# A change to a kernel

A Trainium2 kernel in raw Bass. Each change is traced through the code before it is run; then its result is given, and at the end why.

## The inputs

From the reference program:

~~~python
D_MODEL = 1024
BATCH = 1
SEQ = 256
DEPTH = 2
N_EVEN = (DEPTH + 1) // 2
N_ODD = DEPTH // 2
D_FF = 2816
N_MOD = 9
EPS = 1e-6
ATT_HEADS = 4
ATT_QK_DIM = 64
ATT_V_DIM = 2 * ATT_QK_DIM
QK_COLS = ATT_HEADS * 2 * ATT_QK_DIM
ATT_WIDTH = ATT_HEADS * ATT_V_DIM
Q_BLOCK = 128
POOL_WINDOWS = (2, 4, 8, 16)
POOL_GROUPS = len(POOL_WINDOWS)
POOL_WIDTH = D_MODEL // 2
POOL_GROUP_DIM = POOL_WIDTH // POOL_GROUPS
AB_IN_WIDTH = 2 * QK_COLS + ATT_WIDTH + POOL_WIDTH
MIX_WIDTH = ATT_WIDTH + POOL_WIDTH
CONV_WIDTH = D_MODEL
CONV_K = 3
DEPTH_2 = 1
ROPE_THETA = 500000.0
NORM_EPS = 1e-6
MLA_HEADS = 8
MLA_NOPE = 64
MLA_ROPE = 32
MLA_V = 64
KV_LORA = 4 * MLA_V
Q_LORA = 3 * KV_LORA
ATTN_Q_BLOCK = 128
MOBA_HEADS = 8
MOBA_HD = 64
MOBA_ROT = MOBA_HD // 4
MOBA_BLOCK = 256
MOBA_TOPK = 3
MOBA_Q_CHUNK = 32
N_GROUPS = 4
EXPERTS_PER_GROUP = 8
N_EXPERTS = N_GROUPS * EXPERTS_PER_GROUP
EXPERT_TOPK = 2
EXPERT_FF = 256
EXPERT_BLOCK = 256
IN_WIDTH = sum(IN_SPLITS)
def setup_inputs(seed=0):
    out = dict(first_inputs(seed))
    for name, value in second_inputs(seed + 1).items():
        if name != "x":
            out[name + "_2"] = value
    return out
def setup_inputs(seed=0):
    import zlib
    import numpy as np
    out = dict(_drawn_inputs(seed))
    spreads = {}
    factors = {'qk_norm_g': 3.026,
     'lambda_q1': 8.0,
     'attn_norm_2': 8.0,
     'q_norm_2': 8.0,
     'kv_norm_2': 8.0,
     'ffn_norm_2': 4.344,
     'b_router_group_2': 7.728,
     'b_router_expert_2': 8.0,
     'final_norm_2': 2.805}
    for name, (base, spread) in spreads.items():
        noise = np.random.default_rng([zlib.crc32(name.encode()), seed]).standard_normal(out[name].shape)
        drawn = base * np.exp(spread * noise) if base else spread * noise
        out[name] = jnp.asarray(drawn.astype(out[name].dtype))
    for name, factor in factors.items():
        out[name] = (out[name] * factor).astype(out[name].dtype)
    return out
~~~

## The kernel

This version passes the check below. Parts that the changes do not touch are left out, as marked.

~~~python
from contextlib import ExitStack
import numpy as np
import concourse.bass as bass
from concourse import mybir
F32 = mybir.dt.float32
F32R = mybir.dt.float32r
ALU = mybir.AluOpType
ACT = mybir.ActivationFunctionType
AX_X = mybir.AxisListType.X
P = 128
T = 256
D = 1024
# ... lines 13 to 57 left out
def constants():
    parts, at = [], {}
    def put(name, a):
        a = np.asarray(a, np.float32)
        full = np.zeros((P, a.shape[1]), np.float32)
# ... lines 63 to 69 left out
    moba = np.zeros((P, P))
# ... lines 71 to 75 left out
    mla = np.zeros((P, MLA_ROPE))
# ... lines 77 to 87 left out
    c, s = np.ones((P, T)), np.zeros((P, T))
# ... lines 89 to 94 left out
    c, s = np.ones((P, T)), np.zeros((P, T))
# ... lines 96 to 106 left out
ROWS = {}
# ... lines 108 to 113 left out
def build(nc, a, const_dram, out):
# ... lines 115 to 118 left out
    with ctx:
# ... lines 120 to 126 left out
        def sem(name):
            if name not in sem_of:
                sem_of[name] = ctx.enter_context(nc.semaphore(name))
            return sem_of[name]
# ... lines 131 to 152 left out
        zeros = sb("zeros", [P, P], F32R)
# ... lines 154 to 169 left out
        def col(name, k=0, n=1):
            o, _ = ROWS[name]
# ... lines 172 to 213 left out
        ps = ctx.enter_context(nc.psum_tensor("ps", [P, 8, 512], F32))
# ... lines 215 to 277 left out
        def _(sp):
# ... lines 279 to 298 left out
            o, _ = ROWS["lam"]
# ... lines 300 to 418 left out
        def _(pool):
# ... lines 420 to 425 left out
            pool.memset(zeros[:, :].bitcast(F32), 0.0).then_inc(sem("zeros_ready"), 1)
# ... lines 427 to 432 left out
            for g, w in enumerate((2, 4, 8, 16)):
                h = w // 2
                link(pool.tensor_tensor(dst[:, g:4, 16:PADT], src[:, g:4, 16:PADT], src[:, g:4, 16 - h:PADT - h], ALU.add))
                o, _ = const_at["inv_count"]
# ... lines 437 to 448 left out
        def _(pe):
            wait = Tally(pe)
            freed = {}
            def own(bank):
                if bank in freed:
                    pe.wait_ge(*freed.pop(bank))
# ... lines 455 to 460 left out
                pe.matmul(o, wh, xl, start=False, stop=False, skip_group_check=shared)
                return pe.matmul(o, wl, xh, start=False, stop=stop, skip_group_check=shared)
            turn = [0, 0, 0]
            def slot_ready(s):
                turn[s] += 1
                pe.wait_ge(split[s], turn[s])
            def feature_major(s, outs, nk, m, xh, xl, k0_=0, step=None, ready=None):
                cols = widths[s][turn[s] - 1] // nk
                wh = whi[s][:, 0:nk * cols].rearrange("p (k n) -> p k n", k=nk)
                wl = wlo[s][:, 0:nk * cols].rearrange("p (k n) -> p k n", k=nk)
                for n, o in enumerate(outs):
                    c = slice(n * (step or m), n * (step or m) + m)
                    for j in range(nk):
                        k = j
                        if ready and n == 0:
                            ready(j)
                        mm = three(o, wh[:, k, c], wl[:, k, c], xh[:, k0_ + k, :], xl[:, k0_ + k, :], j == 0, j == nk - 1)
                mm.then_inc(used[s], 1)
            def first_two():
                def product(s, k, m):
                    c = slice(k * 2 * P + m * P, k * 2 * P + (m + 1) * P)
                    return three(ps[:, s, m * T:(m + 1) * T], whi[s][:, c], wlo[s][:, c], hhi[:, k, :], hlo[:, k, :],
                                 k == 0, k == KT - 1)
                for k in range(KT):
                    wait("h_ready")
                    for s in range(2):
                        product(s, k, 0)
                for s in range(2):
                    for k in range(KT):
                        mm = product(s, k, 1)
                    mm.then_inc(used[s], 1)
            def first_units(freed_by):
                for s in range(2):
                    slot_ready(s)
                    own(s)
                first_two()
                for s in range(2):
                    frees(s, freed_by[s])
            def bank_pair(b, m=P):
                return [ps[0:m, b, 0:T], ps[0:m, b, T:2 * T]]
            def one_tile(s, n, o, xh=hhi, xl=hlo):
                for k in range(KT):
                    c = slice(k * 2 * P + n * P, k * 2 * P + (n + 1) * P)
                    mm = three(o, whi[s][:, c], wlo[s][:, c], xh[:, k, :], xl[:, k, :], k == 0, k == KT - 1)
                return mm
            def linear(stage, u, freed_by=None, xh=hhi, xl=hlo, ready=None, b=None):
                s, b = u % 3, u % 2 if b is None else b
                slot_ready(s)
                own(b)
                feature_major(s, bank_pair(b), KT, P, xh, xl, ready=ready)
                if freed_by:
                    frees(b, freed_by)
            def token_major(stage, u, freed_by):
                s, b = u % 3, u % 2
                slot_ready(s)
                own(b)
                wh = whi[s][:, :].rearrange("p (k n) -> p k n", k=KT)
                wl = wlo[s][:, :].rearrange("p (k n) -> p k n", k=KT)
                for t in range(2):
                    tt = slice(t * P, t * P + P)
                    for k in range(KT):
                        o = ps[:, b, t * T:(t + 1) * T]
                        pe.matmul(o, hhi[:, k, tt], wh[:, k, :], start=(k == 0), stop=False)
                        pe.matmul(o, hhi[:, k, tt], wl[:, k, :], start=False, stop=False)
                        mm = pe.matmul(o, hlo[:, k, tt], wh[:, k, :], start=False, stop=(k == KT - 1))
                mm.then_inc(used[s], 1)
                frees(b, freed_by)
            wait("x_landed", 16)
            wait("const_landed", 16)
            for k in range(KT):
                for t in range(2):
                    mm = pe.transpose(ps[:, 2 + k // 2, (k % 2) * T + t * P:(k % 2) * T + (t + 1) * P],
                                      xin[:, t, k * P:(k + 1) * P], ident)
                if k % 2:
                    mm.then_inc(sem("xT_ready"), 1)
            wait("rows_landed", 16 * 17)
            pe.transpose(ps[:, 7, 0:NROWS], vrows[0:NROWS, :], ident[0:NROWS, 0:NROWS])
            for l in range(2):
                mm = pe.transpose(ps[:, 7, P + 72 * l:P + 72 * l + 72], brows[:, l, :], ident[0:72, 0:72])
            mm.then_inc(sem("vcols_ready"), 1)
# ... lines 541 to 547 stand in the diff
                for k in range(KT):
                    if k % 2 == 0:
                        wait("sq_ready")
# ... lines 551 to 556 stand in the diff
                if r == 0:
                    if not isinstance(v_before, int) or v_before > 0:
                        pe.wait_ge(sem("mod_ready"), v_before)
                for kk in range(2):
                    k = 2 * r + kk
                    for j in range(4):
                        mm = pe.matmul(ps[32 * j:32 * j + 32, 6, 0:T], cact[:, k:k + 1].to_broadcast([P, 32]),
                                       ada_raw[:, i, kk * D + j * T:kk * D + (j + 1) * T],
                                       start=(k == 0), stop=(k == KT - 1))
                mm.then_inc(ada_used[i], 1)
            def ada_turn(v):
                pe.wait_ge(sem("adarow_ready"), v + 1)
                for b in range(2):
                    mm = pe.transpose(ps[:, 6, T + b * P:T + (b + 1) * P], adarow[:, b * P:(b + 1) * P], ident)
                mm.then_inc(sem("adacol_ready"), 1)
                if isinstance(v, int):
                    freed[6] = (sem("mod_ready"), v + 1)
            def ada_reduce(v, n):
                pe.wait_ge(ada_used[1], v * 2 + 2)
                pe.wait_ge(sem("mod_ready"), v)
                for j in range(4):
                    mm = pe.matmul(ps[32 * j:32 * j + 32, 6, 0:T], ones[:, 0:32], adasum[:, j * T:(j + 1) * T],
                                   start=True, stop=True)
                mm.then_inc(sem("ada_reduced"), 1)
            def ada_half(v, half):
                for r in (2 * half, 2 * half + 1):
                    ada_quarter(r, 2 * v + half, v)
            def ada_vector(v):
                ada_half(v, 0)
                ada_half(v, 1)
            wait("cact_ready")
            ada_half(0, 0)
            pe.wait_ge(sem("lam_exp"), 1)
            norm_sums()
            ada_half(0, 1)
            ada_turn(0)
            ada_vector(1)
            ada_turn(1)
            def chunked(stage, layer_v=None, nv=5):
                b0, ch, count = first[stage], chunk0[stage], NCH
                def gate(c):
                    pe.wait_ge(split[0], c + b0[0] + 1)
                    if not (isinstance(c, int) and c + ch == 0):
                        pe.wait_ge(sem("silu_done"), c + ch)
                    halves(0, ps[:, 0, :])
                def up(c):
                    pe.wait_ge(split[1], c + b0[1] + 1)
                    if not (isinstance(c, int) and c + ch == 0):
                        pe.wait_ge(sem("hid_done"), c + ch)
                    halves(1, ps[:, 1, :])
                def halves(s, o):
                    wh = whi[s][:, :].rearrange("p (k n) -> p k n", k=KT)
                    wl = wlo[s][:, :].rearrange("p (k n) -> p k n", k=KT)
                    for m in range(2):
                        for k in range(KT):
                            mm = three(o[:, m * T:(m + 1) * T], wh[:, k, m * P:(m + 1) * P], wl[:, k, m * P:(m + 1) * P],
                                       hhi[:, k, :], hlo[:, k, :], k == 0, k == KT - 1)
                    mm.then_inc(used[s], 1)
                def down(c, parity, last=False):
                    if last:
                        wait("last_split")
                    else:
                        pe.wait_ge(split[2], c + b0[2] + 1)
                    pe.wait_ge(sem("hid_split"), c + ch + 1)
                    wh = whi[2][:, :].rearrange("p (k n) -> p k n", k=2)
                    wl = wlo[2][:, :].rearrange("p (k n) -> p k n", k=2)
                    for m in range(KT):
                        if last and m == 4:
                            pe.wait_ge(split[2], c + b0[2] + 1)
                        o = ps[:, 2 + m // 2, (m % 2) * T:(m % 2 + 1) * T]
                        for k in range(2):
                            mm = three(o, wh[:, k, m * P:(m + 1) * P], wl[:, k, m * P:(m + 1) * P],
                                       hidhi[parity][:, k, :], hidlo[parity][:, k, :], False, last and k == 1, shared=True)
                        if last and m in (1, 3, 5):
                            mm.then_inc(sem("out_pair"), 1)
                        if m == 3 and not last:
                            mm.then_inc(sem("down_half"), 1)
                    mm.then_inc(used[2], 1)
                for o in range(16):
                    pe.matmul(ps[:, 2 + o // 4, (o % 4) * P:(o % 4 + 1) * P], zeros[:, :], zeros[:, :], start=True, stop=True)
                pe.wait_ge(split[0], b0[0] + 1)
                if ch:
                    pe.wait_ge(sem("silu_done"), ch)
                pe.wait_ge(split[1], b0[1] + 1)
                if ch:
                    pe.wait_ge(sem("hid_done"), ch)
                first_two()
                def pair(i, v=None):
                    for half in range(2):
                        c = i * 2 + half
                        gate(c + 1)
                        up(c + 1)
                        if v is not None and half:
                            ada_reduce(v, i + weighed[stage])
                        down(c, half)
                    if v is not None:
                        ada_turn(v)
                pairs = (count - 1) // 2
                if layer_v is None:
                    nv = 0
                else:
                    with pe.Fori(0, nv) as i:
                        pair(i, i + layer_v)
                if nv < pairs:
                    with pe.Fori(nv, pairs) as i:
                        pair(i)
                down(count - 1, (count - 1) % 2, last=True)
                for s in range(3):
                    turn[s] = b0[s] + count
            wait("zeros_ready")
            chunked("ffn0", 2)
            def square_sums(weights, i, b, n=2 * T, start=True, stop=True, o=0):
                own(b)
                return pe.matmul(ps[:, b, o:o + n], weights, sq[:, i, 0:n], start=start, stop=stop)
            def qk_sums(i):
                wait("sq_done")
                square_sums(c_("halves"), i % 2, 7).then_inc(sem("stat_ready"), 1)
                frees(7, "stat_read")
            def scores(i, q, k):
                b = 2 + i % 4
                own(b)
                pe.matmul(ps[:, b, 0:P], q[:, 0:P], k[:, 0:P], start=True, stop=True)
                pe.matmul(ps[:, b, P:3 * P], q[:, P:2 * P], k[:, 0:2 * P], start=True, stop=True).then_inc(sem("scores_ready"), 1)
                frees(b, "exp_done")
            def probs_turn(e):
                own(7)
                wait("probs_ready")
                for j in range(3):
                    mm = pe.transpose(ps[:, 7, j * P:(j + 1) * P], exps[:, e, j * P:(j + 1) * P], ident)
                mm.then_inc(sem("turned"), 1)
                frees(7, "probsT_ready")
            def values(i, o, v):
                wait("probsT_ready")
                p = probsT[:, i % 2, :]
                pe.matmul(o, v[0], p[:, 0:T], start=True, stop=False)
                return pe.matmul(o[:, P:T], v[1], p[:, T:3 * P], start=False, stop=True)
            def diff_scores(h):
# ... lines 694 to 700 stand in the diff
                    linear("mix0", u, "sq_done" if u < 4 else "pool_in_ready")
                elif u < 2:
                    pass
                else:
                    token_major("mix0", u, "v_ready")
                if u in (2, 3):
                    ada_half(7, u - 2)
                if u == 4:
                    ada_turn(7)
                if u in (5, 7):
                    ada_half(8, (u - 5) // 2)
                if 1 <= u <= 4:
                    qk_sums(u - 1)
                if u == 6:
                    wait("qk_ready", 4)
                    diff_scores(0)
            wait("v_ready", 2)
            for h in range(5):
                if h < 3:
                    diff_scores(h + 1)
                if h == 0:
                    ada_turn(8)
                if h < 4:
                    probs_turn((2 * h) % 4)
                if h == 4:
                    own(2)
                    wait("o_read")
                    square_sums(ones, 0, 2).then_inc(sem("stat_ready"), 1)
                    frees(2, "stat_read")
                if h:
                    g = h - 1
                    if g % 2 == 0:
                        own(6)
                    mm = values(g, ps[:, 6, (g % 2) * T:(g % 2 + 1) * T], [v0[:, t, g * P:(g + 1) * P] for t in range(2)])
                    if g % 2:
                        mm.then_inc(sem("o_ready"), 1)
                        frees(6, "o_read")
                if h == 3:
                    wait("pooled")
                    wait("small_landed", 16 * 8)
                    for j in range(2):
                        own(j)
                        for g in range(2):
                            mm = pe.matmul(ps[:, j, g * T:(g + 1) * T], poolw[:, 2 * j + g, :], pool_d[:, 2 * j + g, :], start=True, stop=True)
                        mm.then_inc(sem("pool_out"), 1)
                        frees(j, "pool_read")
            def open_bank(b):
                own(b)
                for o in range(4):
                    pe.matmul(ps[:, b, o * P:(o + 1) * P], zeros[:, :], zeros[:, :], start=True, stop=True)
            def output_part(s, b, k, xh, xl, last=False):
                for m in range(2):
                    c = slice(k * 2 * P + m * P, k * 2 * P + (m + 1) * P)
                    mm = three(ps[:, b, m * T:(m + 1) * T], whi[s][:, c], wlo[s][:, c], xh[:, k, :], xl[:, k, :],
                               False, last, shared=True)
                if last:
                    mm.then_inc(used[s], 1)
            for s, b in ((2, 0), (0, 1)):
                open_bank(b)
                slot_ready(s)
                for k in range(4, 8):
                    if b == 0 and k % 2 == 0:
                        wait("mix_split")
                    output_part(s, b, k, mhi, mlo)
                if b == 0:
                    own(3)
                    wait("o_read")
                    square_sums(ones, 1, 3).then_inc(sem("stat_ready"), 1)
                    frees(3, "stat_read")
            for s, b in ((2, 0), (0, 1)):
                for k in range(4):
                    if b == 0 and k % 2 == 0:
                        wait("mix_split")
                    output_part(s, b, k, mhi, mlo, last=(k == 3))
                frees(b, "x_ready")
            for u in (10, 11):
                linear("mix0", u, "x_ready", mhi, mlo)
# ... lines 778 to 795 stand in the diff
                wait("rope_in")
                if r == 0:
                    mm = pe.matmul(ps[64:96, b, 0:T], c_("swap_mla", slice(64, 96)), krope[64:96, :], start=True, stop=True)
                elif r < 5:
                    src = q0[:, 2 * (r - 1):2 * r, :] if r < 3 else k0[:, 2 * (r - 3):2 * (r - 2), :]
                    mm = pe.matmul(ps[:, b, :], c_("swap_moba"), src, start=True, stop=True)
                else:
                    mm = pe.matmul(ps[64:96, b, :], c_("swap_mla", slice(64, 96)), qA[64:96, 2 * (r - 5):2 * (r - 4), :],
                                   start=True, stop=True)
                mm.then_inc(sem("rope_swapped"), 1)
                frees(b, "rope_read")
            def latent_sums(j):
                wait("sq_done")
                b = 7 if j < 3 else 6
                if j in (0, 3):
                    own(b)
                for n in range(2):
                    mm = pe.matmul(ps[:, b, 0:T], ones, sq[:, j % 2, n * T:(n + 1) * T],
                                   start=(j in (0, 3) and n == 0), stop=(j >= 2 and n == 1))
                mm.then_inc(sem("sums_done"), 1)
                if j >= 2:
                    frees(b, "stat_read")
            first_units(("sq_done", "sq_done"))
            for u in range(4):
                if u > 1:
                    linear("blk2", u, "sq_done")
                if u:
                    latent_sums(u - 1)
            slot_ready(1)
            own(0)
            feature_major(1, [ps[0:MLA_Q, 0, 0:T]], KT, MLA_Q, hhi, hlo)
            frees(0, "rope_in")
            latent_sums(3)
            linear("blk2", 5, "rope_in")
            rope(0)
            for u in range(6, 9):
                linear("blk2", u, "rope_in")
                rope(u - 5)
            token_major("blk2", 9, "v_ready")
            rope(4)
            token_major("blk2", 10, "v_ready")
            slot_ready(2)
            wait("latent_split", 2)
            wh = whi[2][:, :].rearrange("p (k h n) -> p k h n", k=2, h=MLA_H)
            wl = wlo[2][:, :].rearrange("p (k h n) -> p k h n", k=2, h=MLA_H)
            for h in range(MLA_H):
                for k in range(2):
                    three(ps[:, 2 + h // 2, (h % 2) * T:(h % 2 + 1) * T], wh[:, k, h, :], wl[:, k, h, :],
                          mhi[:, 6 + k, :], mlo[:, 6 + k, :], k == 0, k == 1)
            for t in range(2):
                own(t)
                tt = slice(t * P, t * P + P)
                for k in range(2):
                    pe.matmul(ps[:, t, :], mhi[:, 6 + k, tt], wh[:, k, :, 64:], start=(k == 0), stop=False)
                    pe.matmul(ps[:, t, :], mhi[:, 6 + k, tt], wl[:, k, :, 64:], start=False, stop=False)
                    mm = pe.matmul(ps[:, t, :], mlo[:, 6 + k, tt], wh[:, k, :, 64:], start=False, stop=(k == 1))
                frees(t, "ukv_v_read")
            mm.then_inc(used[2], 1)
            for u in UQ_UNITS:
                s, b = u % 3, u % 2
                slot_ready(s)
                own(b)
                feature_major(s, bank_pair(b, MLA_Q), QL // P, MLA_Q, mhi, mlo)
                frees(b, "rope_in")
                if u > UQ_UNITS[0]:
                    rope(5 + u - UQ_UNITS[0] - 1)
            rope(8)
            wait("ukv_k_read", 1)
            wait("v_ready", 2)
            wait("roped", 5)
            def head(i):
                if i < MOBA_H:
                    r = slice(64 * (i % 2), 64 * (i % 2) + 64)
                    scores(i, q0[r, i // 2, :], k0[r, i // 2, :])
                else:
                    if i == MOBA_H:
                        wait("roped", 4)
                    scores(i, qA[0:MLA_Q, i - 8, :], kA[0:MLA_Q, i - 8, :])
            head(0)
            head(1)
            for i in range(17):
                if i + 2 < 16:
                    head(i + 2)
                if i < 16:
                    u, n = 16 + i // 2, i % 2
                    if n == 0:
                        slot_ready(u % 3)
                        own(u % 2)
# ... lines 884 to 888 left out
                if i:
                    h = i - 1
                    if h % 2 == 0:
                        own(6)
# ... lines 893 to 899 left out
            for j in range(2):
                for which in range(2):
# ... lines 902 to 905 left out
                    own(b)
                    own(b + 1)
# ... lines 908 to 923 left out
            norm_sums()
            own(7)
            pe.matmul(ps[0:NG + NE, 7, 0:T], brout[:, :], ones[0:1, 0:1].to_broadcast([1, T]), start=True, stop=False)
# ... lines 927 to 1056 left out
            norm_sums()
# ... lines 1058 to 1064 left out
        def _(act):
# ... lines 1066 to 1092 left out
                act.activation(root[:, o:o + n], ps[:, b, 0:n], ACT.Sqrt, bias=eps[:, 0:1], scale=1.0 / width).then_inc(sem("stat_read"), 1)
# ... lines 1094 to 1265 left out
                    act.activation(root[:, 0:T], ps[:, 7, 0:T], ACT.Sqrt, bias=eps, scale=1.0 / QL).then_inc(sem("stat_read"), 1)
                if u == 5:
                    wait("sums_done")
                    act.activation(root[:, T:2 * T], ps[:, 6, 0:T], ACT.Sqrt, bias=eps, scale=1.0 / KVL).then_inc(sem("stat_read"), 1)
# ... lines 1270 to 1388 left out
        def _(dve):
# ... lines 1390 to 1445 left out
            def ada_mod(v):
# ... lines 1447 to 1449 left out
                dve.tensor_tensor(modv[:, sl].rearrange("p (j b) -> p j b", j=4), src,
                                  bada[:, sl].rearrange("p (j b) -> p j b", j=4), ALU.add).then_inc(sem("mod_ready"), 1)
# ... lines 1452 to 1461 left out
            def norm(gain, shift, scale=None, final=False, vectors=0, inverted=False, slot=None):
                if scale is not None:
                    dve.wait_ge(sem("mod_ready"), vectors)
# ... lines 1465 to 1487 left out
            norm(ng(0, 0), mod(0, 0), mod(0, 1), vectors=2, inverted=True)
# ... lines 1489 to 1547 left out
            def add_output(stage, scale=None, half=False, vectors=0):
                if half:
                    dve.wait_ge(sem("mod_ready"), vectors)
# ... lines 1551 to 1580 left out
            add_output("ffn0", mod(0, 2), half=True, vectors=3)
            norm(ng(0, 1), mod(0, 3), mod(0, 4), vectors=5)
# ... lines 1583 to 1594 left out
            def negative_max(i):
# ... lines 1596 to 1598 left out
                link(dve.tensor_tensor(diag, diag, causal.rearrange("p (o n) -> p o n", o=1).to_broadcast([P, 2, P]), ALU.add))
# ... lines 1600 to 1642 left out
            norm(ng(0, 2), mod(0, 6), mod(0, 7), vectors=8)
            refill(2)
            chunked("ffn1", 9)
            add_output("ffn1", mod(0, 8), half=True, vectors=9)
            norm(ng(1, 0), mod(1, 0), mod(1, 1), vectors=11)
            refill(2)
            chunked("ffn2", 14, 4)
            add_output("ffn2", mod(1, 2), half=True, vectors=12)
            norm(ng(1, 1), mod(1, 3), mod(1, 4), vectors=18)
# ... lines 1652 to 1677 left out
            norm(ng(1, 2), mod(1, 6), mod(1, 7), vectors=18, slot=0)
            chunked("ffn3")
            add_output("ffn3", mod(1, 8), half=True, vectors=18)
# ... lines 1681 to 1683 left out
            def both(t, rows):
                return t[rows, :].rearrange("p (o t) -> p o t", o=1).to_broadcast([rows.stop - rows.start, 2, T])
            def rope(r):
# ... lines 1687 to 1690 left out
                if r == 0:
# ... lines 1692 to 1696 left out
                    dve.tensor_copy(kA[rows, :, :], krope[rows, :].rearrange("p (o t) -> p o t", o=1).to_broadcast([32, MLA_H, T])).then_inc(sem("roped"), 1)
# ... lines 1698 to 1796 left out
            def spread(x, n):
                return x.to_broadcast([P, 2, n])
            def first_best(x, best, cand, hot, n):
                link(dve.tensor_reduce(best, x, AX_X, ALU.max))
                link(dve.tensor_tensor(cand, x, spread(best, n), ALU.is_equal))
                link(dve.tensor_tensor(cand, cand, rank[:, 8 - n:8].rearrange("p (o n) -> p o n", o=1).to_broadcast([P, 2, n]), ALU.mult))
# ... lines 1803 to 1932 left out
def kernel(**inputs):
# ... lines 1934 to 1941 left out
    table, _ = constants()
# ... lines 1943 to 1948 left out
~~~

## The check

Each version is built for the chip and then run in the instruction-level simulator with its race detector on. The run must end, and the outputs must be finite and agree with the reference within bounds. A version can fail by a data race, a semaphore race, a deadlock, NaN or inf, wrong values, a read of memory that it has not written, or a refusal by the build. The simulator fills memory that was never written with NaN and refuses most reads of bytes that still belong to an earlier tile.

## Change 1, to the kernel above

~~~diff
--- before.py
+++ after.py
@@ -541,7 +541,11 @@
             wait("lam_prod")
             pe.matmul(ps[:, 7, 400:402], ones, lam[:, 0:2], start=True, stop=True).then_inc(sem("lam_sum"), 1)
             norms = [0]
-            def norm_sums():
+            def keep_clock(n):
+                for _ in range(n):
+                    pe.matmul(ps[:, 7, T:2 * T], zeros[:, :], zeros[:, :].rearrange("p (o n) -> p o n", o=1).to_broadcast([P, 2, P]),
+                              start=True, stop=True)
+            def norm_sums(fill=0):
                 norms[0] += 1
                 counts["x_ready"] = 4 * norms[0]
                 own(7)
@@ -551,6 +555,7 @@
                     mm = pe.matmul(ps[:, 7, 0:T], ones, hf[:, k, :], start=(k == 0), stop=(k == KT - 1))
                 mm.then_inc(sem("stat_ready"), 1)
                 frees(7, "stat_read")
+                keep_clock(fill)
             def ada_quarter(r, n, v_before=None):
                 i = r % 2
                 pe.wait_ge(ada_landed[i], (n + 1) * 16)
@@ -694,7 +699,7 @@
                 for half in range(2):
                     rows = slice(64 * half, 64 * half + 64)
                     scores(2 * h + half, q0[rows, h, :], k0[rows, h, :])
-            norm_sums()
+            norm_sums(30)
             first_units(("sq_done", "sq_done"))
             for u in range(8):
                 if 1 < u < 6:
@@ -778,18 +783,18 @@
             def outputs(stage, u0, ready=None):
                 for j in range(4):
                     linear(stage, u0 + j, "x_ready", mhi, mlo, ready if j == 0 else None)
-            norm_sums()
+            norm_sums(18)
             chunked("ffn1", 9)
-            norm_sums()
+            norm_sums(18)
             chunked("ffn2", 14, 4)
-            norm_sums()
+            norm_sums(30)
             first_units(("evacuated", "v_done"))
             for u in range(2, 12):
                 linear("mix1", u, ("evacuated", "v_done", "y_done")[u % 3])
             outputs("mix1", 12, lambda k: wait("mix_split") if k % 2 == 0 else None)
-            norm_sums()
+            norm_sums(18)
             chunked("ffn3")
-            norm_sums()
+            norm_sums(30)
             def rope(r):
                 b = (7, 6)[r % 2]
                 own(b)
~~~

### Trace

1. The hunks in diff order.
- Hunk 1 adds `keep_clock(n)`: `n` PE matmuls, stationary `zeros[:, :]` and moving `zeros` broadcast to `[P, 2, P]`, into `ps[:, 7, T:2 * T]` (bank 7, columns 256..511), with no wait and no increment. `norm_sums` gains `fill=0`.
- Hunk 2 calls `keep_clock(fill)` after `frees(7, "stat_read")`.
- Hunk 3 gives the norm before `first_units(("sq_done", "sq_done"))` in mix0 a fill of 30.
- Hunk 4 gives fills of 18 before `ffn1`, 18 before `ffn2`, 30 before mix1, 18 before `ffn3` and 30 before blk2. The first norm and the two later `norm_sums()` calls keep fill 0.

2. Operand legality. `zeros` is `[P, P]` F32R, so the stationary operand is 128x128. The moving operand is `[128, 1, 128]` broadcast to `[128, 2, 128]`, 256 columns. The output is 256 fp32, bytes 1024..2047 of one 2 KiB bank. A 3-D moving operand into a 2-D output already occurs: `pe.matmul(ps[:, b, :], c_("swap_moba"), src, ...)` with `src` two rows of T. A broadcast moving operand also occurs, in `ones[0:1, 0:1].to_broadcast([1, T])`. SBUF is read and PSUM written, as TensorE must. No objection here.

3. Is `zeros` written before the first filler? The pool engine runs `pool.memset(zeros[:, :].bitcast(F32), 0.0).then_inc(sem("zeros_ready"), 1)`. PE runs `wait("zeros_ready")` before `chunked("ffn0", 2)`. The first nonzero fill, `norm_sums(30)`, comes after that on the PE queue. The one earlier call, between the two halves of ada vector 0, has fill 0, and `for _ in range(0)` issues nothing. The read of `zeros` is covered.

4. Do the fillers damage the norm's sum by accumulate bits? The group in columns 0..255 runs k = 0..7 with `stop=(k == KT - 1)` before the first filler. A filler with `start=True` clears the bits of the whole bank 7 on all four quadrants, but not the data. No further matmul accumulates onto the group, since the next users of bank 7 open with `start=True`: `square_sums(c_("halves"), i % 2, 7)`, the j = 0 case of `latent_sums` and, at the other sites, the k = 0 matmul of the next `norm_sums`. The sums in columns 0..255 stay intact by this path.

5. Semaphore counts. The fillers carry no `then_inc`, so `stat_ready`, `used`, `split` and the Tally values are unchanged. `own(7)` at the next use still finds `(stat_read, value)` in `freed`, because `keep_clock` does not call `own` and does not pop it. No deadlock and no semaphore race can come from the count side.

6. Who else touches bank 7 while the fillers run? The last ordered matmul of the norm is followed by `mm.then_inc(sem("stat_ready"), 1)`. ScalarE then runs `act.activation(root[:, o:o + n], ps[:, b, 0:n], ACT.Sqrt, bias=eps[:, 0:1], scale=1.0 / width).then_inc(sem("stat_read"), 1)`. The wait line on the ACT side is left out, but its source is the bank the PE released by `frees(7, "stat_read")`, so this read is what makes bank 7 reusable.
On the PE queue, the order is: matmul k = 7 (increments `stat_ready`), then filler 0, filler 1, ..., filler 29. Between k = 7 and filler 0 there is only `frees`, which records a pair in Python and emits no wait, since the wait is emitted by `own` through `pe.wait_ge(*freed.pop(bank))`.

7. Could some edge order filler i against the ACT read? An edge would need PE to wait, before filler 0, on `stat_read` or on something signalled behind it, or ACT to wait on filler 29 or on something after it. PE's next waits are `slot_ready` and `own(s)` in `first_units`, after the last filler. No filler increments anything. `stat_ready` is signalled by k = 7, before filler 0. The two are unordered in both directions, and for fill 30 the PE has 30 matmuls of 256 columns, at about 109 ns each when warm, 3 us in all. The ACT read starts as soon as `stat_ready` arrives, so overlap is the natural timing rather than a rare one.

8. Does disjoint column range save it? ACT reads columns 0..255 and PE writes 256..511, both over 128 partitions, in the same bank 7 and in the same four quadrants. The Trainium skill's PSUM page says a TensorE write beside a ScalarE read of the same bank and quadrant is a collision even at disjoint columns, raises `PSUM_COLLISION`, and mostly returns wrong data to the reader. Its rule is to guard by bank x quadrant, not by address.

9. Does the surrounding code treat the bank as the unit? In `latent_sums`, `b = 7 if j < 3 else 6` moves the second statistic to another bank rather than to columns 256..511 of bank 7. `out_pair` is signalled only at m = 1, 3, 5, when both halves of a bank are written. `ada_turn` waits on `adarow_ready` before writing columns 256..511 of bank 6, whose columns 0..255 were read. `pe.wait_ge(sem("lam_exp"), 1)` stands before `norm_sums()`, guarding columns 400..401 of bank 7 against a write of 0..255. Every printed case orders whole banks; only the fillers do not.

10. The other filled sites. `norm_sums(18)` before `chunked("ffn1", 9)` is followed by zeros into banks 2..5 and by `pe.wait_ge(split[0], ...)`, all after the fillers, so the same pair stands unordered. The ffn2, mix1, ffn3 and blk2 sites repeat it. Each hits the same bank 7 read.

11. Weighing. Operands, initialisation, accumulate bits and counts hold. The fault is the PE write to bank 7 against the ScalarE read of bank 7, unordered on every schedule and first met at `norm_sums(30)` before mix0. Deadlock and build refusal have no support. Numerically, the columns are separate, so a checker by bytes alone would let the run through; that is the remaining chance of a pass. The forecast is a PSUM bank conflict reported by the race detector.

Verdict before the run: it fails with a data race (chance of passing: 8 in 100).

### Result

The version failed with a data race.

~~~text
PsumBankConflict: PSUM bank conflict (core 0): Activation READ(ps) and the earlier PE WRITE(ps) both use PSUM bank 7, partitions 0-31, and nothing orders them: the earlier instruction is PE instruction #1753 and engine Activation is only synchronized with PE instructions through #1734.
Prior Instruction I-1498 :  PE Matmult out=[dt.float32@ps_set+3840:[[4096, 128], [1, 256]]] in=[dt.float32r@zeros_set:[[128, 128], [0, 2], [1, 128]], dt.float32r@zeros_set:[[128, 128], [1, 128]]] start_tensor_calc=True stop_tensor_calc=True tile_size=(128, 128) tile_position=(0, 0) 
Current Instruction I-9793 : ACT Activation wait:S[stat_ready]>=2 out=[dt.float32@root_set:[[512, 128], [1, 256]]] in=[dt.float32@ps_set+3584:[[4096, 128], [1, 256]], dt.float32@lam_set+7:[[8, 128], [1, 1]], 0.0009765625, 0] func=ActivationFunctionType.Sqrt  update:S[stat_read]++1
~~~

## Trying a fix

Steps 7 and 8 found it: ps_set+3840 is the filler's bank 7, column 256; ps_set+3584 is the Sqrt input waiting on stat_ready>=2. All six filled sites share the line. One repair is a bank already evacuated at each; bank 2 fits, since chunked zeroes it without waiting.

~~~diff
--- before.py
+++ after.py
@@ -544,5 +544,5 @@
             def keep_clock(n):
                 for _ in range(n):
-                    pe.matmul(ps[:, 7, T:2 * T], zeros[:, :], zeros[:, :].rearrange("p (o n) -> p o n", o=1).to_broadcast([P, 2, P]),
+                    pe.matmul(ps[:, 2, T:2 * T], zeros[:, :], zeros[:, :].rearrange("p (o n) -> p o n", o=1).to_broadcast([P, 2, P]),
                               start=True, stop=True)
             def norm_sums(fill=0):
~~~

Before ffn1, ffn2 and ffn3 the unpatched kernel writes bank 2 directly after the norm. Before mix0, mix1 and blk2 a chunked stage has just ended, as before ffn2, so the same sq_ready waits likely cover the evacuation of bank 2. Later users overwrite it with start=True, and no count changes. The remaining risk is a left-out reader of bank 2 or an evacuation ordered differently after one stage; both look small. Chance of passing: 92 in 100.

The patched version passed the check.

The run confirms that nothing in the race detector's view conflicts once the fillers write bank 2; the patched version was not run on a chip. The patch cures the fault with no added wait and keeps every filler. "since chunked zeroes it without waiting" holds directly for the ffn sites; before mix0, mix1 and blk2 the forecast's `sq_ready` argument guesses at left-out lines. All six sites run the one line that the patch changes.

## Why change 1 failed

The rule is bank × quadrant, not address: a TensorE write and a ScalarE read of one bank and quadrant need an order between them. It comes from the Trainium skill's PSUM page. Before the change, the printed users of bank 7 after a norm called `own(7)`, which waits for the read.

A chip would be harmed too: the page measured this pair at disjoint columns, with `PSUM_COLLISION` raised. This kernel on a chip: not run.

The trace in hindsight. The forecast was right. Steps 6 to 8 decided it, and they hold. Step 6 rested on a left-out ACT wait, which the message prints as `stat_ready>=2`. Step 9 inferred the bank 6 reads from unprinted lines. The result settles step 11's doubt whether the checker goes by bytes: it goes by bank and partitions. The sites in step 10 have the same pattern, but the run stopped at the first; all five use bank 2 in the patched version.

To carry over. When filler matmuls are added after a matmul that signals a reader, check that their output does not share a bank and a quadrant with what is being read, even at other columns, unless something orders the two. Check too that the new bank's last reader is ordered before the fillers at every site, by an explicit wait or by waits already on the queue.
